# A change to a kernel

A Trainium2 kernel in Tile. Each change is traced through the code before it is run; then its result is given, and at the end why.

## The inputs

From the reference program:

~~~python
D_MODEL = 1024
BATCH = 1
SEQ = 1024
DEPTH = 2
DEC_BATCH = 1
DEC_SEQ = 1024
PAST_LEN = 128
N_EVEN = (DEPTH + 1) // 2
N_ODD = DEPTH // 2
EPS = 1e-5
D_SSD = D_MODEL
SSD_HEAD_DIM = 64
SSD_HEADS = D_SSD // SSD_HEAD_DIM
SSD_GROUPS = 2
SSD_STATE = 64
SSD_CHUNK = 128
D_CONV = 5
CONV_CH = D_SSD + 2 * SSD_GROUPS * SSD_STATE
D_ATT = D_MODEL
DA_HEAD_DIM = 64
DA_HEADS = D_ATT // (2 * DA_HEAD_DIM)
Q_BLOCK = 128
N_BUCKETS = 32
MAX_DISTANCE = 128
IN_AB = D_SSD + CONV_CH + 2 * SSD_HEADS + 4 * D_ATT
D_AB = D_SSD + D_ATT
D_S5 = D_MODEL
S5_GROUP = 16
S5_GROUPS = D_S5 // S5_GROUP
S5_STATE = 64
IN_C = 2 * D_S5
kernel_name = 'hybrid_ssd_diffattn_s5_encoder'
_first_inputs = setup_inputs
_narrow_inputs = setup_inputs
~~~

The reference program's inputs, by name, type and shape:

~~~text
x_prompt: float32 [1, 1024, 1024]
x_sample: float32 [1, 1024, 1024]
norm_w: float32 [2, 1024]
final_norm_w: float32 [1024]
rel_bias: float32 [32, 8]
w_in_ab: float32 [1, 1024, 6432]
conv_w: float32 [1, 5, 1280]
conv_b: float32 [1, 1280]
ssd_dt_bias: float32 [1, 2, 16]
ssd_A_log: float32 [1, 2, 16]
ssd_D: float32 [1, 16]
ssd_norm_w: float32 [1, 1024]
diff_lambda: float32 [1, 4, 64]
diff_subln_w: float32 [1, 128]
w_out_ab: float32 [1, 2048, 1024]
w_in_c: float32 [1, 1024, 2048]
s5_lambda_re: float32 [1, 2, 64, 64]
s5_lambda_im: float32 [1, 2, 64, 64]
s5_log_dt: float32 [1, 2, 64]
s5_B_re: float32 [1, 64, 64, 16]
s5_B_im: float32 [1, 64, 64, 16]
s5_C_re: float32 [1, 2, 64, 16, 64]
s5_C_im: float32 [1, 2, 64, 16, 64]
s5_D: float32 [1, 1024]
w_glu: float32 [1, 1024, 1024]
b_glu: float32 [1, 1024]
w_out_c: float32 [1, 1024, 1024]
~~~

## The kernel

This version passes the check below. Parts that the changes do not touch are left out, as marked.

~~~python
import math
from contextlib import ExitStack, contextmanager
import numpy as np
import concourse.bass as bass
import concourse.bacc as bacc
import concourse.tile as tile
from concourse import mybir
from concourse.bass_utils import run_bass_kernel_spmd
from concourse.masks import make_identity
F32 = mybir.dt.float32
F32R = mybir.dt.float32r
BF16 = mybir.dt.bfloat16
I32 = mybir.dt.int32
AF = mybir.ActivationFunctionType
AL = mybir.AluOpType
AX = mybir.AxisListType
PSUM = bass.MemoryType.PSUM
DRAM = bass.MemoryType.DRAM
S = 1024
D = 1024
NT = 8
H_SSD = 16
H_ATT = 8
EPS = 1e-5
VPRIO = 1000000
EVD, EVS = 5, 7
SLATE = 400
EB, ACOMB = 4, 2
HFAST = True
WB, WR = 18, 4
TOPL = 2048
Z0, X0, DT0, Q0, K0, V0, G0 = 0, 1024, 2304, 2336, 3360, 4384, 5408
BUCKET_EDGES = (8, 12, 16, 23, 32, 46, 64, 91)
def bucket_onehot():
    rel = np.arange(-1023, 1024)
    n = np.abs(rel)
    b = np.where(n < 8, n, 7 + sum((n >= e).astype(np.int64) for e in BUCKET_EDGES))
    b = b + np.where(rel > 0, 16, 0)
    oh = np.zeros((32, TOPL), np.float32)
    oh[b, np.arange(2047)] = 1.0
    return oh
class Kern:
    def __init__(self, ctx, tc, ins, outs):
        self.ctx, self.tc, self.nc = ctx, tc, tc.nc
        self.i = ins
        self.outs = outs
        self.n = 0
        self.queue = []
        self.dram = ctx.enter_context(tc.tile_pool(name="dram", bufs=1, space=DRAM))
        self.const = ctx.enter_context(tc.tile_pool(name="const", bufs=1))
        self.wp = ctx.enter_context(tc.tile_pool(name="wp", bufs=1))
        self.ap_ = ctx.enter_context(tc.tile_pool(name="actp", bufs=1))
        self.io = ctx.enter_context(tc.tile_pool(name="io", bufs=1))
        self.ps = ctx.enter_context(tc.tile_pool(name="ps", bufs=1, space=PSUM))
    def nm(self, p):
        self.n += 1
        return f"{p}_{self.n}"
    def dt_(self, shape, name, dt=F32):
        return self.dram.tile(shape, dt, tag=name, name=name)
    def ct(self, shape, name, dt=F32):
        return self.const.tile(shape, dt, tag=name, name=name)
    def psq(self):
        return self.ps.tile([128, 512], F32, tag="q", name=self.nm("q"), bufs=3)
    def psv(self):
        return self.ps.tile([128, 512], F32, tag="pv", name=self.nm("pv"), bufs=1)
    def pst(self):
        return self.ps.tile([128, 512], F32, tag="tr", name=self.nm("tr"), bufs=2)
    def psd(self):
        t = self.cur["ps"]
        return self.ps.tile([128, 512], F32, tag=t, name=self.nm(t), bufs=2)
    def hot(self):
        return self.tc.high_priority(offset=0)
    @contextmanager
    def stream(self, vec, pool=None, bufs=0):
        old = getattr(self, "cur", None)
        self.cur = dict(ps="tr" if vec else "dn", px="v" if vec else "p", ev=(pool, bufs))
        if vec:
            with self.tc.high_priority(offset=VPRIO):
                yield
        else:
            yield
        self.cur = old
    def dma(self, out, in_):
        self.nc.sync.dma_start(out=out, in_=in_)
    def mm(self, out, l, r, start, stop):
        self.nc.tensor.matmul(out, lhsT=l, rhs=r, start=start, stop=stop)
    def tt(self, out, a, b, op, eng=None):
        (eng or self.nc.vector).tensor_tensor(out=out, in0=a, in1=b, op=op)
    def stt(self, out, a, sc, b, op0, op1):
        self.nc.vector.scalar_tensor_tensor(out=out, in0=a, scalar=sc, in1=b, op0=op0, op1=op1)
    def ts(self, out, a, s1, op0, s2=None, op1=None):
        if op1 is None:
            self.nc.vector.tensor_scalar(out=out, in0=a, scalar1=s1, scalar2=None, op0=op0)
        else:
            self.nc.vector.tensor_scalar(out=out, in0=a, scalar1=s1, scalar2=s2, op0=op0, op1=op1)
    def act(self, out, in_, func=AF.Copy, **kw):
        self.nc.scalar.activation(out=out, in_=in_, func=func, **kw)
    def tp(self, out, in_, n=128):
        self.nc.tensor.transpose(out, in_, self.ident[:n, :n])
    C4 = dict(ab=2, E=3, G=2, x=2, y=4)
    def c4(self, sp, tag, shape=(128, 1024)):
        n = int(np.prod(shape[1:]))
        t = sp.tile([128, 1028 if tag == "ab" else 1024], F32, tag=tag, name=self.nm(tag), bufs=self.C4[tag])
        t = t[:shape[0], :n]
        if len(shape) == 3:
            t = t.rearrange("p (a b) -> p a b", b=shape[2])
        return t
    def rsqrt(self, pool, src, n, mul, add, extra=None, tag="rs", fast=False):
        nc = self.nc
        tag = self.cur["px"] + tag
        x = pool.tile([128, n], F32, tag=tag + "x", name=self.nm("rsx"), bufs=2)
        i_ = pool.tile([128, n], I32, tag=tag + "i", name=self.nm("rsi"), bufs=2)
        y = pool.tile([128, n], F32, tag=tag + "y", name=self.nm("rsy"), bufs=2)
        u = pool.tile([128, n], F32, tag=tag + "u", name=self.nm("rsu"), bufs=2)
# ... lines 115 to 129 left out
        for _ in range(3):
# ... lines 131 to 137 left out
    def setup(self):
# ... lines 139 to 141 left out
        def mask(name, cm, pat, base):
            t = self.ct([128, 128], name)
            nc.gpsimd.affine_select(out=t, in_=self.ones, pattern=[[pat, 128]], channel_multiplier=cm,
                                    base=base, compare_op=AL.is_ge, fill=0.0)
            return t
# ... lines 147 to 174 left out
        with self.tc.tile_pool(name="lam", bufs=1) as p:
            lq = p.tile([128, 4, 64], F32, tag="lq", name="lq")
            self.dma(lq, i["diff_lambda"].rearrange("o a b -> o (a b)").to_broadcast([128, 256]))
            pr = p.tile([128, 2, 64], F32, tag="pr", name="lpr")
            self.tt(pr, lq[:, 0::2, :], lq[:, 1::2, :], AL.mult)
            sm = p.tile([128, 2], F32, tag="sm", name="lsm")
# ... lines 181 to 185 left out
    def setup_bias(self, pool):
        nc = self.nc
        oh = pool.tile([32, TOPL], F32, tag="oh", name="oh")
        self.dma(oh, self.i["onehot"])
        rb = pool.tile([32, 8], F32, tag="rb", name="rb")
        self.dma(rb, self.i["rel_bias"])
        bh = pool.tile([8, TOPL], F32, tag="bh", name="bh")
# ... lines 193 to 203 left out
    def tick(self):
        if self.queue:
            self.queue.pop(0)()
    def load_w(self, w, c0, k0=0):
        hi, lo = [], []
        for k in range(8):
            raw = self.wp.tile([128, 512], F32, tag="raw", name=self.nm("raw"), bufs=WR)
            self.dma(raw, w[k0 + k * 128:k0 + k * 128 + 128, c0:c0 + 512])
            h = self.wp.tile([128, 512], F32R, tag="whl", name=self.nm("wh"), bufs=WB)
            l = self.wp.tile([128, 512], F32R, tag="whl", name=self.nm("wl"), bufs=WB)
            self.act(h, raw)
            self.tt(l, raw, h.bitcast(F32), AL.subtract, self.nc.gpsimd)
            hi.append(h)
            lo.append(l)
        return hi, lo
    def slots(self):
        return [[None, None], [None, None]]
    def slot(self):
        return tuple(self.ap_.tile([128, 4, 512], F32R, tag="act", name=self.nm("ac"), bufs=8)
                     for _ in range(2))
    def load_half(self, sl, th, hf):
        for kq in range(2):
            a = self.slot()
            for n, part in enumerate(a):
                self.dma(part.bitcast(F32), th[n, hf][4 * kq:4 * kq + 4].rearrange("k p t -> p k t"))
            sl[kq][hf] = a
    def load_slots(self, th):
        sl = self.slots()
        for hf in range(2):
            self.load_half(sl, th, hf)
        return sl
    def store_T(self, th, t, kq, hl):
        c = slice((t % 4) * 128, (t % 4) * 128 + 128)
        for n in range(2):
            self.dma(th[n, t // 4][4 * kq:4 * kq + 4, :, c].rearrange("k p t -> p k t"), hl[n].bitcast(F32))
    def store_split(self, src, th, t, kq, scale=1.0, wcol=None):
        hl = [self.ev(F32R).rearrange("p (k t) -> p k t", t=128) for _ in range(2)]
        self.tr_split2(src, hl[0], hl[1], slice(0, 128), scale, wcol, self.psv)
        self.store_T(th, t, kq, hl)
    def mm_fm(self, out, sl, w, cb, hf):
        hi, lo = w
        c = slice(cb * 128, cb * 128 + 128)
        for k in range(8):
            ah, al = sl[k // 4][hf]
            wh, wl = hi[k][:, c], lo[k][:, c]
            self.mm(out, wh, ah[:, k % 4, :], k == 0, False)
            self.mm(out, wh, al[:, k % 4, :], False, False)
            self.mm(out, wl, ah[:, k % 4, :], False, k == 7)
    def mm_tm(self, out, sl, w, t):
        hi, lo = w
        c = slice((t % 4) * 128, (t % 4) * 128 + 128)
        for k in range(8):
            ah, al = sl[k // 4][t // 4]
            wh, wl = hi[k], lo[k]
            self.mm(out, ah[:, k % 4, c], wh, k == 0, False)
            self.mm(out, ah[:, k % 4, c], wl, False, False)
            self.mm(out, al[:, k % 4, c], wh, False, k == 7)
    def tr_split(self, src, kq, hi, lo, cols):
        p = self.pst().rearrange("p (k t) -> p k t", t=128)
        for k in range(4):
            self.tp(p[:, k, :], src[:, (kq * 4 + k) * 128:(kq * 4 + k) * 128 + 128])
        self.split(p, hi[:, :, cols], lo[:, :, cols])
    def split(self, p, hi, lo, scale=1.0):
        self.act(hi, p, AF.Copy, scale=scale)
        if scale == 1.0:
            self.tt(lo, p, hi.bitcast(F32), AL.subtract)
        else:
            self.stt(lo, p, scale, hi.bitcast(F32), AL.mult, AL.subtract)
    def sumsq(self, x, acc, j=None):
        if j is None:
            j = self.io.tile([128, x.free_size()], BF16, tag=self.cur["px"] + "junk", name=self.nm("junk"), bufs=1)
        self.act(j, x, AF.Square, accum_out=acc)
    def small(self, n, tag="sm"):
        return self.io.tile([128, n], F32, tag=self.cur["px"] + tag, name=self.nm(tag), bufs=4)
    def tr_split2(self, src, hi, lo, cols, scale=1.0, wcol=None, ps=None):
        p = (ps or self.psd)().rearrange("p (k t) -> p k t", t=128)
        for k in range(4):
            self.tp(p[:, k, :], src[:, k * 128:k * 128 + 128])
        if wcol is None:
            self.split(p, hi[:, :, cols], lo[:, :, cols], scale)
        else:
            q = src.rearrange("p (k t) -> p k t", t=128)
            self.tt(q, p, wcol.unsqueeze(2).to_broadcast([128, 4, 128]), AL.mult)
            self.act(hi[:, :, cols], q)
            self.tt(lo[:, :, cols], q, hi[:, :, cols].bitcast(F32), AL.subtract, self.nc.gpsimd)
    def norm_first(self, sl, x, nw, p):
        wb = p.tile([128, 1024], F32, tag="wb", name="wb", bufs=1)
        self.dma(wb, nw.unsqueeze(0).to_broadcast([128, 1024]))
        jk = p.tile([128, 1024], BF16, tag="jk", name="jk", bufs=1)
        for hf in range(2):
            a = [self.slot(), self.slot()]
            sl[0][hf], sl[1][hf] = a
            xt = p.tile([128, 4, 1024], F32, tag="xt", name=self.nm("xt"), bufs=2)
            ss = p.tile([128, 4], F32, tag="ss", name=self.nm("ss"), bufs=2)
# ... lines 298 to 302 left out
            for t in range(4):
                for kq in range(2):
# ... lines 305 to 310 left out
                    self.split(q, a[kq][0][:, :, o], a[kq][1][:, :, o])
    def norm_rows(self, sl, rows, nw, r, ps=None):
        x = {}
        def load(t):
            x[t] = [self.ev(), self.ev()]
            for kq in range(2):
                self.dma(x[t][kq], rows(t)[:, kq * 512:kq * 512 + 512])
        def one(t):
            hf, c = t // 4, slice((t % 4) * 128, (t % 4) * 128 + 128)
            if t % 4 == 0:
                sl[0][hf], sl[1][hf] = self.slot(), self.slot()
            for kq in range(2):
                self.ts(x[t][kq], x[t][kq], r(t), AL.mult)
                self.tr_split2(x[t][kq], sl[kq][hf][0], sl[kq][hf][1], c, wcol=nw[:, 4 * kq:4 * kq + 4], ps=ps)
        def first(t):
            with self.tc.high_priority(offset=VPRIO):
                if t == 0:
                    load(t)
                if t < 7:
                    load(t + 1)
                one(t)
        return [lambda t=t: first(t) for t in range(8)]
    def ev(self, dt=F32):
        pool, bufs = self.cur["ev"]
        return pool.tile([128, 512], dt, tag="ev", name=self.nm("ev"), bufs=bufs)
    def silu2(self, p, out):
        th = self.ev()
        self.act(th, p, AF.Tanh, scale=0.5)
        self.stt(out, th, 1.0, p, AL.add, AL.mult)
# ... lines 340 to 362 left out
        x1 = self.dt_([1024, 1024], f"x1{s}")
# ... lines 364 to 385 left out
    def conv(self, s, d, sp, x):
        dtT = x["dtT"] = self.c4(sp, "y", (32, 1024))
        self.dma(dtT, d["xr", 10][0:32])
        for b in (8, 9, 0, 1, 2, 3, 4, 5, 6, 7):
# ... lines 390 to 401 left out
            else:
                n = "BT" if b == 8 else "CT"
                o = x[n] = sp.tile([128, 1024], F32, tag=n, name=self.nm(n), bufs=1)
                oT = x["B"] = sp.tile([128, 8, 128], F32, tag="Bt", name=self.nm("Bt"), bufs=1) if b == 8 else x["B"]
# ... lines 406 to 416 left out
    def proj_qk(self, s, sl, d):
        w = self.i["w_in_ab"][0]
        for which, c0 in (("q", Q0), ("k", K0)):
            for blk in range(2):
                ww = self.load_w(w, c0 + blk * 512)
                for cb in range(4):
                    h = blk * 4 + cb
                    for hf in range(2):
# ... lines 425 to 432 left out
                        yield 5.2
    def proj_tm(self, s, sl, d, which, c0, nxt=None):
        w = self.i["w_in_ab"][0]
        for nb in range(2):
# ... lines 437 to 457 left out
    def ssd_dt(self, x, d, sp):
        nc = self.nc
        SH = (128, 2, 8, 16)
        def t(n, shape=SH):
            return sp.tile(list(shape), F32, tag="dt_" + n, name=self.nm(n), bufs=1)
# ... lines 463 to 469 left out
        for dr in range(2):
# ... lines 471 to 476 left out
        self.act(ef, ef, AF.Exp, scale=-1.0)
# ... lines 478 to 488 left out
        for dr in range(2):
# ... lines 490 to 492 left out
        def sums(lf, lb):
            p = self.pst()
            for dr, l in ((0, lf), (1, lb)):
                self.mm(p[:, dr * 128:dr * 128 + 128], l, a[:, dr].rearrange("p c h -> p (c h)"), True, True)
            return p[:, 0:256]
# ... lines 498 to 502 left out
        for dr in range(2):
            self.tp(p[:, dr * 128:dr * 128 + 128], acs[:, dr].rearrange("p c h -> p (c h)"))
        self.act(aT[:, 0:256], p[:, 0:256])
        for dr in range(2):
# ... lines 507 to 511 left out
        pv = p.rearrange("p (d c h) -> p d c h", d=2, h=16)
        for dr in range(2):
# ... lines 514 to 517 left out
    def load_x(self, d, c, sp):
        xc = self.c4(sp, "x", (128, 16, 64))
        self.dma(xc.rearrange("p h e -> p (h e)"), d["xs"][c].rearrange("p b e -> p (b e)"))
        return xc
    def ssd_state(self, x, xc, c, dr, sp):
        xw = self.c4(sp, "y", (128, 16, 64))
        self.tt(xw, xc, x["w"][:, dr, c].unsqueeze(2).to_broadcast([128, 16, 64]), AL.mult)
        p = self.pst()
        for g in range(2):
            self.mm(p[64 * g:64 * g + 64, :], x["B"][:, c, 64 * g:64 * g + 64],
                    xw[:, 8 * g:8 * g + 8, :], True, True)
        return p
    def ssd(self, s, x, d, sp):
# ... lines 531 to 533 left out
        for c in range(7, 0, -1):
# ... lines 535 to 537 left out
            Hn = sp.tile([128, 8, 64], F32, tag="Hf", name=self.nm("Hb"), bufs=2)
# ... lines 539 to 548 left out
        for c in range(8):
            xc = self.load_x(d, c, sp)
            ct = slice(c * 128, c * 128 + 128)
            M = []
            for g in range(2):
                hs = slice(8 * g, 8 * g + 8)
                gr = slice(64 * g, 64 * g + 64)
                AB = []
# ... lines 557 to 561 left out
                E = AB[1]
# ... lines 563 to 569 left out
                P = sp.tile([128, 2, 128], F32, tag="P", name=self.nm("P"), bufs=1)
                self.tt(P[:, 0, :], cb[:, 0:128], self.UI, AL.mult)
                self.tt(P[:, 1, :], cb[:, 0:128], self.LI, AL.mult)
                G = []
# ... lines 574 to 586 left out
            if c < 7:
                Hbc = sp.tile([128, 8, 64], F32, tag="Hbl", name=self.nm("Hbl"), bufs=1)
# ... lines 589 to 611 left out
            if c < 7:
                p = self.ssd_state(x, xc, c, 0, sp)
                pv = p.rearrange("p (h e) -> p h e", e=64)
                Hn = sp.tile([128, 8, 64], F32, tag="Hf", name=self.nm("Hf"), bufs=2)
# ... lines 616 to 629 left out
    def ssd_out(self, ys, c, yf, zt, sp):
# ... lines 631 to 634 left out
        for kq in range(2):
            hl = [sp.tile([128, 4, 128], F32R, tag="yhl", name=self.nm("yhl"), bufs=2) for _ in range(2)]
# ... lines 637 to 645 left out
    def head(self, s, h, d, hp):
# ... lines 647 to 649 left out
        for m in (1, 0):
            Kt[m] = hp.tile([128, 1024], F32R, tag="K", name=self.nm("K"), bufs=3)
# ... lines 652 to 655 left out
        V = {}
        for n in ("vh", "vl"):
            for q in range(2):
                v = hp.tile([128, 4, 128], F32R, tag="V", name=self.nm("V"), bufs=4)
                self.dma(v.bitcast(F32), d[n, nb][q * 4:q * 4 + 4, :, hc].rearrange("k p e -> p k e"))
                V[n, q] = v
        s0 = hp.tile([128, 8], F32, tag="s0", name=self.nm("s0"), bufs=2)
        for half in range(2):
            oall = hp.tile([128, 4, 128], F32, tag="oall", name=self.nm("oall"), bufs=2)
            ssq = hp.tile([128, 4], F32, tag="ssq", name=self.nm("ssq"), bufs=2)
            gt = hp.tile([128, 4, 128], F32, tag="gt", name=self.nm("gt"), bufs=2)
            w0 = 512 if half == 0 else 0
            Tb = hp.tile([128, 1408], F32, tag=f"Tb{half}", name=self.nm("Tb"), bufs=1)
            self.dma(Tb, bass.AP(tensor=tk.tensor, offset=tk.offset + 127 + w0, ap=[[TOPL - 1, 128], [1, 1408]]))
            self.dma(gt, d["g", nb][half * 4:half * 4 + 4, :, hc].rearrange("k p e -> p k e"))
            for blk in range(2):
                b = half * 2 + blk
                qc = slice(b * 256, b * 256 + 256)
                Q = []
                for m in range(2):
                    q = hp.tile([128, 256], F32R, tag=f"Q{m}", name=self.nm("Q"), bufs=2)
# ... lines 677 to 680 left out
                Ql = hp.tile([64, 2, 256], F32R, tag="Ql", name=self.nm("Ql"), bufs=2)
                self.dma(Ql.bitcast(F32), d["q", h][1, :, qc].rearrange("(m p) t -> p m t", m=2))
                wT = {}
                for q in range(2):
                    for n in ("h", "l"):
                        wT[n, q] = hp.tile([128, 4, 256], F32R, tag="wT", name=self.nm("wT"), bufs=4)
                for t2 in range(2):
                    t = b * 2 + t2
                    cq = slice(t2 * 128, t2 * 128 + 128)
                    E = []
                    st = hp.tile([128, 8], F32, tag="st", name=self.nm("st"), bufs=4)
                    for m in (1, 0):
                        e = hp.tile([128, 1024], F32, tag="e", name=self.nm("e"), bufs=EB)
# ... lines 694 to 727 left out
                oT = hp.tile([128, 256], F32, tag="oT", name=self.nm("oT"), bufs=1)
# ... lines 729 to 739 left out
    def head_out(self, ya, h, half, oall, ssq, s0, gt, hp):
        s2 = hp.tile([128, 4], F32, tag="s2", name=self.nm("s2"), bufs=2)
# ... lines 742 to 747 left out
        py = self.psv()
        for t4 in range(4):
# ... lines 750 to 754 left out
    def flush(self):
        if self.pending is not None:
            next(self.pending, None)
    def out0(self, s, d, part, x, sl1=None):
        sl = self.load_slots(d[("ys", "ya")[part]])
        if part == 1:
            ss = self.io.tile([128, 2, 8], F32, tag="oss", name=self.nm("oss"), bufs=2)
# ... lines 762 to 788 left out
    def s5_setup(self, p):
        nc, i = self.nc, self.i
        def t(n, shape, dt=F32, bufs=1):
            return p.tile(list(shape), dt, tag="m_" + n, name=self.nm(n), bufs=bufs)
        def by_pair(src_ps, dst):
            for gp in range(2):
                for dr in range(2):
                    nc.vector.tensor_copy(
                        out=dst[64 * gp:64 * gp + 64, dr, :].rearrange("p (a b) -> p a b", a=2),
                        in_=src_ps[:, dr * 64:dr * 64 + 64].rearrange("p (a g b) -> p a g b", a=2, g=2)[:, :, gp, :])
# ... lines 799 to 810 left out
        for gp in range(2):
# ... lines 812 to 815 left out
        def v():
            k[0] += 1
            return t(f"v{k[0]}", (128, 2, 32))
        mag, th, r, n = v(), v(), v(), v()
# ... lines 820 to 822 left out
        MG = 12582912.0
# ... lines 824 to 832 left out
        q2, sn, cs = v(), v(), v()
        self.tt(q2, r, r, AL.mult)
        def poly(out, co):
            self.ts(out, q2, co[0], AL.mult)
            for c in co[1:]:
                self.stt(out, out, c, q2, AL.add, AL.mult)
# ... lines 839 to 842 left out
        for _ in range(2):
# ... lines 844 to 848 left out
        pw = [t("pwr", (128, 2, 32, 9)), t("pwi", (128, 2, 32, 9))]
        nc.gpsimd.memset(pw[0][:, :, :, 0], 1.0)
        nc.gpsimd.memset(pw[1][:, :, :, 0], 0.0)
        ar, ai = pw[0][:, :, :, 1], pw[1][:, :, :, 1]
        self.tt(ar, mag, cs, AL.mult)
        self.tt(ai, mag, sn, AL.mult)
        t1, t2 = v(), v()
        for e in range(2, 9):
            br, bi = pw[0][:, :, :, e - 1], pw[1][:, :, :, e - 1]
            self.tt(t1, br, ar, AL.mult)
            self.tt(t2, bi, ai, AL.mult)
            self.tt(pw[0][:, :, :, e], t1, t2, AL.subtract)
            self.tt(t1, br, ai, AL.mult)
            self.tt(t2, bi, ar, AL.mult)
            self.tt(pw[1][:, :, :, e], t1, t2, AL.add)
        self.a8 = self.ct([128, 2, 2, 2, 16, 2], "a8")
        for dr in range(2):
            for a in range(2):
                pr = slice(16 * a, 16 * a + 16)
                for x in range(2):
                    nc.vector.tensor_copy(out=self.a8[:, a, 0, x, :, dr], in_=pw[0][:, dr, pr, 8])
                nc.vector.tensor_copy(out=self.a8[:, a, 1, 0, :, dr], in_=pw[1][:, dr, pr, 8])
                self.ts(self.a8[:, a, 1, 1, :, dr], pw[1][:, dr, pr, 8], -1.0, AL.mult)
# ... lines 872 to 874 left out
        self.tt(den, den, t1, AL.add)
        nc.vector.reciprocal(out=den, in_=den)
        self.ts(nr, ar, -1.0, AL.add)
        self.tt(t1, nr, lr, AL.mult)
        self.tt(t2, ai, li, AL.mult)
        self.tt(cr, t1, t2, AL.add)
        self.tt(cr, cr, den, AL.mult)
        self.tt(t1, ai, lr, AL.mult)
        self.tt(t2, nr, li, AL.mult)
        self.tt(ci, t1, t2, AL.subtract)
        self.tt(ci, ci, den, AL.mult)
# ... lines 886 to 909 left out
        tb = t("tb", (128, 32, 16))
        for dr in range(2):
# ... lines 912 to 934 left out
        self.MIN = [self.dt_([128, 2, 4, 128], f"MIN{k_}") for k_ in range(16)]
        self.MOUT = [self.dt_([128, 4, 4, 128], f"MOUT{k_}") for k_ in range(8)]
        NP = 4
        for q in range(32 // NP):
# ... lines 939 to 941 left out
                def pwk(x, lo, n, rev):
                    ap = pw[x][:, dr, pr, lo:lo + n]
                    if rev:
                        ap = ap[:, :, ::-1]
                    return ap.unsqueeze(3).to_broadcast([128, NP, n, 16])
# ... lines 947 to 985 left out
            for qq in range(NP // 2):
# ... lines 987 to 998 left out
                if qi % 8 == 0:
                    KA = t("KA", (128, 8, 240), bufs=2)
                KS = KA[:, qi % 8]
# ... lines 1002 to 1010 left out
        self.T = [self.dt_([16, 128, 2, 128], f"T{a}") for a in range(2)]
# ... lines 1012 to 1017 left out
    def proj_1(self, s, d, sl):
        for blk in range(4):
            ww = self.load_w(self.i["w_in_c"][0], blk * 512)
            for t in range(8):
                p = self.psd()
                self.mm_tm(p, sl, ww, t)
                o = self.ev()
                rows = slice(t * 128, t * 128 + 128)
                with self.hot():
                    if blk < 2:
# ... lines 1028 to 1030 left out
                if blk < 2:
                    self.dma(d["u", blk][rows], o)
                else:
                    self.dma(d["zc", blk - 2][rows], o)
                self.tick()
    def s5_in(self, s, a, d, sp):
        u = sp.tile([128, 32, 8, 16], F32, tag="u", name=self.nm("u"), bufs=1)
        for t in range(8):
            r = self.ev()
            self.dma(r, d["u", a].rearrange("(c t) f -> t c f", t=8)[t])
            self.nc.vector.tensor_copy(out=u[:, :, t, :], in_=r.rearrange("p (g c) -> p g c", c=16))
        U = u.rearrange("p g t c -> p g (t c)")
        for q in range(8):
            p = self.pst()
            for k in range(4):
                self.tp(p[:, k * 128:k * 128 + 128], U[:, 4 * q + k, :])
            self.act(U[:, 4 * q:4 * q + 4, :].rearrange("p g x -> p (g x)"), p)
            yield 0.5
        return U
    def s5_state(self, s, a, U, sp):
        nc = self.nc
        X = sp.tile([128, 2, 16, 2, 129], F32, tag="X", name=self.nm("X"), bufs=1)
        nc.gpsimd.memset(X[:, :, :, 0, 0], 0.0)
        nc.gpsimd.memset(X[:, :, :, 1, 128], 0.0)
        for gi in range(16):
            if gi % 2 == 0:
                m2 = sp.tile([128, 2, 4, 128], F32, tag="mio", name=self.nm("mi"), bufs=3)
                self.dma(m2, self.MIN[8 * a + gi // 2])
            mi = m2[:, gi % 2]
            p = self.psq().rearrange("p (x c) -> p x c", c=128)
            for gp in range(2):
                for x in range(4):
                    self.mm(p[64 * gp:64 * gp + 64, x, :], mi[:, x, 64 * gp:64 * gp + 64], U[:, 16 * gp + gi, :],
                            True, True)
            for dr in range(2):
                self.act(X[:, :, gi, dr, (1 - dr):(1 - dr) + 128], p[:, 2 * dr:2 * dr + 2, :])
            yield 1.0
        tb = sp.tile([128, 2, 2, 32], F32, tag="tb", name=self.nm("tb"), bufs=1)
        tv = tb.rearrange("p y x (g d) -> p y (x g) d", d=2)
        Xv = X.rearrange("p x g d c -> p (x g) (d c)")
        av = self.a8[:, a].rearrange("p y x g d -> p y (x g) d")
        def at(c):
            return Xv[:, :, c + 1:129 + 127 - c + 1:129 + 126 - 2 * c]
        for c in range(1, 127):
            old, new = at(c - 1), at(c)
            self.tt(tv, old.unsqueeze(1).to_broadcast([128, 2, 32, 2]), av, AL.mult)
            self.tt(new, new, tv[:, 0], AL.add)
            new = new.rearrange("p (x g) d -> p x g d", x=2)
            self.tt(new, new, tb[:, 1, ::-1, :].rearrange("p x (g d) -> p x g d", d=2), AL.add)
            if c % 4 == 3:
                yield 3.0
        return X
    def s5_out(self, s, a, U, X, d, sp):
        hrow = d["h"][a].rearrange("(c t) f -> c t f", t=8)
        for q in range(2):
            hb = {}
            for q4 in range(2):
                ps = [self.psq(), self.psq()]
                for k in range(4):
                    gi = q * 8 + q4 * 4 + k
                    if k % 2 == 0:
                        mo = sp.tile([128, 2, 4, 128], F32, tag="mio", name=self.nm("mo"), bufs=3)
                        self.dma(mo, self.MOUT[4 * a + gi // 4][:, gi % 4:gi % 4 + 2])
                        tm = sp.tile([128, 2, 2, 128], F32, tag="tm", name=self.nm("tm"), bufs=2)
                        self.dma(tm, self.T[a][gi:gi + 2].rearrange("g k b c -> k g b c"))
                    for gp in range(2):
                        rr = slice(64 * gp, 64 * gp + 64)
                        o = ps[gp].rearrange("p (t g c) -> p g t c", t=8, c=16)[:, k]
                        self.mm(o, U[:, 16 * gp + gi, :], tm[:, k % 2, gp, :], True, False)
                        for dr in range(2):
                            for ri in range(2):
                                self.mm(o, X[rr, ri, gi, dr, dr:dr + 128], mo[rr, k % 2, 2 * dr + ri, :], False,
                                        dr == 1 and ri == 1)
                for gp in range(2):
                    p = ps[gp]
                    w, h = self.ev(), self.ev()
                    self.act(w, p, AF.Square)
                    self.ts(w, w, 0.044715, AL.mult, 1.0, AL.add)
                    self.tt(w, w, p, AL.mult)
                    self.act(w, w, AF.Tanh, scale=math.sqrt(2.0 / math.pi))
                    self.stt(h, w, 1.0, p, AL.add, AL.mult)
                    hb[gp, q4] = h = h.rearrange("p (t x) -> p t x", t=8)
                    f0 = gp * 256 + q * 128 + q4 * 64
                    self.dma(hrow[:, :, f0:f0 + 64], h)
                yield 4.3
            for gp in range(2):
                kf = a * 4 + gp * 2 + q
                for hf in range(2):
                    p = self.pst()
                    for t4 in range(4):
                        for q4 in range(2):
                            self.mm(p[64 * q4:64 * q4 + 64, t4 * 128:t4 * 128 + 128], hb[gp, q4][:, hf * 4 + t4, :],
                                    self.ident, True, True)
                    hl = [self.ev(F32R), self.ev(F32R)]
                    self.split(p, hl[0], hl[1], 0.5)
                    for n in range(2):
                        self.dma(d["hg"][n, hf][kf], hl[n].bitcast(F32))
            yield 1.0
    def glu(self, s, d, big=None):
        sl = self.load_slots(d["hg"])
        ex = big or self.cur["ev"][0]
        ld = lambda: (ex.tile([128, 512], F32, tag="ld", name=self.nm("ld"), bufs=6) if big else self.ev())
        sy = None
        if big:
            sy = [[tuple(big.tile([128, 4, 512], F32R, tag="yc", name=self.nm("yc"), bufs=8) for _ in range(2))
                   for _ in range(2)] for _ in range(2)]
        late = []
        def store(y, t, nb):
            if big:
                c = slice((t % 4) * 128, (t % 4) * 128 + 128)
                self.tr_split2(y, sy[nb][t // 4][0], sy[nb][t // 4][1], c, 0.125, ps=self.psv)
            else:
                self.store_split(y, d["yc"], t, nb, 0.125)
        for nb in range(2):
            bg = ld()
            self.dma(bg, self.i["b_glu"][0:1, nb * 512:nb * 512 + 512].to_broadcast([128, 512]))
            ww = self.load_w(self.i["w_glu"][0], nb * 512)
            hrow = d["h"][nb].rearrange("(c t) f -> t c f", t=8)
            zrow = d["zc", nb].rearrange("(c t) f -> t c f", t=8)
            for t in range(8):
                h2, zc = ld(), ld()
                self.dma(h2, hrow[t])
                self.dma(zc, zrow[t])
                self.tt(h2, h2, zc, AL.mult, self.nc.gpsimd)
                p = self.psd()
                self.mm_tm(p, sl, ww, t)
                if late:
                    store(*late.pop())
                y = zc
                self.tt(y, p, bg, AL.add)
                self.act(y, y, AF.Tanh, scale=0.5)
                self.stt(y, y, 1.0, h2, AL.add, AL.mult)
                late.append((y, t, nb))
        store(*late.pop())
        return sy
    def out1(self, s, d, out, sl=None):
        sl = sl or self.load_slots(d["yc"])
        rows = d["x1"].rearrange("(c t) f -> t c f", t=8)
        orow = out.rearrange("(c t) f -> t c f", t=8)
        ss = self.io.tile([128, 8, 2], F32, tag="fss", name=self.nm("fss"), bufs=2)
# ... lines 1171 to 1197 left out
    @staticmethod
    def result(g):
        while True:
            try:
                next(g)
            except StopIteration as e:
                return e.value
    @staticmethod
    def drain(g):
        for _ in g:
            pass
    def run(self):
# ... lines 1210 to 1212 left out
        def work(name, side="left"):
            return tc.tile_pool(name=name, bufs=1, side=side, reuse_waits="tile")
        def D0(s, sl, nxt=None):
            self.proj_fm(s, sl, d[s])
            for which, c0 in (("z", Z0), ("qk", 0), ("v", V0), ("g", G0)):
                if which == "qk":
                    self.drain(self.proj_qk(s, sl, d[s]))
                else:
                    self.proj_tm(s, sl, d[s], which, c0, nxt if which == "g" else None)
            self.queue += nxt or []
        @contextmanager
        def P(bufs, pool):
            with self.stream(False, pool, bufs):
                yield
        def V(name, f, bufs=0):
            with self.stream(True), work(name) as sp:
                self.cur["ev"] = (sp, bufs)
                f(sp)
        def ST(sp):
            self.setup_bias(sp)
        def MS(sp):
            self.drain(self.s5_setup(sp))
        def SS(s):
            def f(sp):
                x = {}
                self.drain(self.conv(s, d[s], sp, x))
                self.ssd_dt(x, d[s], sp)
                self.drain(self.ssd(s, x, d[s], sp))
            return f
        def HH(s):
            def f(sp):
                self.pending = None
                for h in range(8):
                    self.drain(self.head(s, h, d[s], sp))
                self.flush()
                self.flush()
            return f
        def S5(s):
            def f(sp):
                for a in range(2):
                    g = self.s5_in(s, a, d[s], sp)
                    U = self.result(g)
                    X = self.result(self.s5_state(s, a, U, sp))
                    self.drain(self.s5_out(s, a, U, X, d[s], sp))
            return f
        rx = self.ct([128, 8], "rx")
        def NR(sp):
            ss = sp.tile([128, 8], F32, tag="ss", name="ss1", bufs=1)
            for t in range(8):
                xt = sp.tile([128, 1024], F32, tag="x", name=self.nm("xt"), bufs=3)
                jk = sp.tile([128, 1024], BF16, tag="jk", name=self.nm("jk"), bufs=1)
                self.dma(xt, xs[1][t * 128:t * 128 + 128, :])
                self.sumsq(xt, ss[:, t:t + 1], jk)
            self.nc.vector.tensor_copy(out=rx, in_=self.rsqrt(sp, ss, 8, 1.0 / D, EPS, fast=True))
        def NF(sp):
            self.norm_first(sl0, xs[0], self.i["norm_w"][0], sp)
        sl0, sl1, h0, h1 = (self.slots() for _ in range(4))
        self.ident = self.ct([128, 128], "ident")
        make_identity(self.nc, self.ident)
        V("nf", NF)
        with tc.high_priority(offset=-SLATE):
            self.setup()
        V("nr", NR)
        with work("evd", "right") as ep:
            with P(EVD, ep):
                D0(0, sl0, self.norm_rows(sl1, lambda t: xs[1][t * 128:t * 128 + 128, :], self.nw[:, 0, :],
                                           lambda t: rx[:, t:t + 1]))
            V("bias", ST)
            V("msetup", MS)
            V("ssd0", SS(0))
# ... lines 1283 to 1303 left out
def build(nc, names_shapes, out_shapes):
    ins = {n: nc.dram_tensor(f"in_{n}_dram", sh, F32, kind="ExternalInput").ap() for n, sh in names_shapes}
    outs = [nc.dram_tensor(f"out_{i}_dram", sh, F32, kind="ExternalOutput").ap()
            for i, sh in enumerate(out_shapes)]
    with tile.TileContext(nc, schedule_with_timeline_sim=True) as tc:
        with ExitStack() as ctx:
            k = Kern(ctx, tc, ins, [o[0] for o in outs])
            k.run()
    return k
def kernel(**inputs):
    nc = bacc.Bacc("TRN2", target_bir_lowering=False, num_devices=1)
    arrays = {n: np.ascontiguousarray(a) for n, a in inputs.items()}
    arrays["onehot"] = bucket_onehot()
    build(nc, [(n, a.shape) for n, a in arrays.items()], [(1, S, D), (1, S, D)])
    nc.finalize()
    r = run_bass_kernel_spmd(nc, [{f"in_{n}_dram": a for n, a in arrays.items()}], core_ids=[0])
    return r.results[0]["out_0_dram"], r.results[0]["out_1_dram"]
~~~

## The check

Each version is built for the chip and then run in the instruction-level simulator with its race detector on. The run must end, and the outputs must be finite and agree with the reference within bounds. A version can fail by a data race, a semaphore race, a deadlock, NaN or inf, wrong values, a read of memory that it has not written, or a refusal by the build. The simulator fills memory that was never written with NaN and refuses most reads of bytes that still belong to an earlier tile. Tile gives a tile its slot at its first write; tiles of one tag take their slots in the order in which the code first writes them, while other ready work may be reordered; a deadlock over slots is found when the kernel is built. The race detector takes semaphore waits and drains, with what follows from them, as order. Queue order serves between TensorE's matmuls and transposes, except in the row-tile case below; on another engine it does not order a compute instruction's write after an earlier compute instruction's read, whatever the distance. It also counts as data races, when nothing orders them, two engines on one PSUM bank and 32-partition quadrant, reads included; two matmuls from different row tiles of one tiling mode into one bank and quadrant; and two Pool instructions in which different Q7 cores both read or both write the same 16 partitions, the cores being counted from each operand's start partition. A wait on an engine's compute instruction covers its earlier compute instructions. Most reads of SBUF or PSUM bytes last written under another tensor's name are refused, padding included.

## Change 1, to the kernel above

~~~diff
--- before.py
+++ after.py
@@ -29,6 +29,9 @@
 HFAST = True
 WB, WR = 18, 4
 TOPL = 2048
+TENG = (0, 1)
+SENG = (0, 1, 1, 0, 0)
+MB, TB, BB, HB, XB, INK = 3, 3, 3, 3, 3, 4
 Z0, X0, DT0, Q0, K0, V0, G0 = 0, 1024, 2304, 2336, 3360, 4384, 5408
 BUCKET_EDGES = (8, 12, 16, 23, 32, 46, 64, 91)
 def bucket_onehot():
@@ -861,14 +864,17 @@
             self.tt(t1, br, ai, AL.mult)
             self.tt(t2, bi, ar, AL.mult)
             self.tt(pw[1][:, :, :, e], t1, t2, AL.add)
-        self.a8 = self.ct([128, 2, 2, 2, 16, 2], "a8")
-        for dr in range(2):
-            for a in range(2):
-                pr = slice(16 * a, 16 * a + 16)
-                for x in range(2):
-                    nc.vector.tensor_copy(out=self.a8[:, a, 0, x, :, dr], in_=pw[0][:, dr, pr, 8])
-                nc.vector.tensor_copy(out=self.a8[:, a, 1, 0, :, dr], in_=pw[1][:, dr, pr, 8])
-                self.ts(self.a8[:, a, 1, 1, :, dr], pw[1][:, dr, pr, 8], -1.0, AL.mult)
+        self.r8 = self.ct([128, 2, 32], "r8")
+        self.tt(self.r8, mag, mag, AL.mult)
+        for _ in range(2):
+            self.tt(self.r8, self.r8, self.r8, AL.mult)
+        self.w8 = [self.ct([128, 2, 32], f"w8{x}") for x in range(2)]
+        c8, s8 = self.w8
+        for k_ in range(3):
+            self.tt(t2, sn, cs, AL.mult)
+            self.tt(cs, sn, sn, AL.mult)
+            self.ts(c8 if k_ == 2 else cs, cs, -2.0, AL.mult, 1.0, AL.add)
+            self.ts(s8 if k_ == 2 else sn, t2, 2.0, AL.mult)
         den, nr, cr, ci = v(), v(), v(), v()
         self.tt(den, lr, lr, AL.mult)
         self.tt(t1, li, li, AL.mult)
@@ -1033,99 +1039,148 @@
                 else:
                     self.dma(d["zc", blk - 2][rows], o)
                 self.tick()
-    def s5_in(self, s, a, d, sp):
-        u = sp.tile([128, 32, 8, 16], F32, tag="u", name=self.nm("u"), bufs=1)
+    def s5_turns(self, p):
+        self.TAB = self.dt_([128, 32, 2, 2, 128], "TAB")
+        for dr in range(2):
+            for a in range(4):
+                pr = slice(8 * a, 8 * a + 8)
+                eng = TENG[dr] and self.nc.gpsimd or self.nc.vector
+                tab = p.tile([128, 2, 8, 128], F32, tag=f"tab{dr}", name=self.nm("tab"), bufs=2)
+                tmp = p.tile([128, 2, 8, 64], F32, tag=f"tmp{dr}", name=self.nm("tmp"), bufs=1)
+                T = tab if dr == 0 else tab[:, :, :, ::-1]
+                for x in range(2):
+                    self.act(T[:, x, :, 0], self.w8[x][:, dr, pr])
+                n = 1
+                while n < 128:
+                    wr, wi = (T[:, x, :, n - 1].unsqueeze(2).to_broadcast([128, 8, n]) for x in range(2))
+                    br, bi = T[:, 0, :, 0:n], T[:, 1, :, 0:n]
+                    u, v = tmp[:, 0, :, 0:n], tmp[:, 1, :, 0:n]
+                    orr, oi = T[:, 0, :, n:2 * n], T[:, 1, :, n:2 * n]
+                    self.tt(u, bi, wi, AL.mult, eng)
+                    self.tt(orr, br, wr, AL.mult, eng)
+                    self.tt(orr, orr, u, AL.subtract, eng)
+                    self.tt(v, bi, wr, AL.mult, eng)
+                    self.tt(oi, br, wi, AL.mult, eng)
+                    self.tt(oi, oi, v, AL.add, eng)
+                    n *= 2
+                for x in range(2):
+                    self.dma(self.TAB[:, pr, x, dr, :], tab[:, x])
+    def s5_in(self, a, q, d, sp):
+        u = sp.tile([128, 16, 8, 16], F32, tag="u", name=self.nm("u"), bufs=2)
+        rows = d["u", a].rearrange("(c t) (g f) -> t c g f", t=8, g=2)
         for t in range(8):
-            r = self.ev()
-            self.dma(r, d["u", a].rearrange("(c t) f -> t c f", t=8)[t])
-            self.nc.vector.tensor_copy(out=u[:, :, t, :], in_=r.rearrange("p (g c) -> p g c", c=16))
+            r = self.ev()[:, 0:256]
+            self.dma(r.rearrange("p (g f) -> p g f", g=2), rows[t][:, :, q * 128:q * 128 + 128])
+            self.tt_copy(u[:, :, t, :], r.rearrange("p (g c) -> p g c", c=16))
         U = u.rearrange("p g t c -> p g (t c)")
-        for q in range(8):
+        for x in range(4):
             p = self.pst()
             for k in range(4):
-                self.tp(p[:, k * 128:k * 128 + 128], U[:, 4 * q + k, :])
-            self.act(U[:, 4 * q:4 * q + 4, :].rearrange("p g x -> p (g x)"), p)
-            yield 0.5
+                self.tp(p[:, k * 128:k * 128 + 128], U[:, 4 * x + k, :])
+            self.act(U[:, 4 * x:4 * x + 4, :].rearrange("p g x -> p (g x)"), p)
         return U
-    def s5_state(self, s, a, U, sp):
+    def tt_copy(self, o, i):
+        self.nc.gpsimd.tensor_copy(out=o, in_=i)
+    def s5_pair(self, pg, k, U, sp):
         nc = self.nc
-        X = sp.tile([128, 2, 16, 2, 129], F32, tag="X", name=self.nm("X"), bufs=1)
-        nc.gpsimd.memset(X[:, :, :, 0, 0], 0.0)
-        nc.gpsimd.memset(X[:, :, :, 1, 128], 0.0)
-        for gi in range(16):
-            if gi % 2 == 0:
-                m2 = sp.tile([128, 2, 4, 128], F32, tag="mio", name=self.nm("mi"), bufs=3)
-                self.dma(m2, self.MIN[8 * a + gi // 2])
-            mi = m2[:, gi % 2]
-            p = self.psq().rearrange("p (x c) -> p x c", c=128)
+        mi = sp.tile([128, 4, 128], F32, tag="mi", name=self.nm("mi"), bufs=MB)
+        self.dma(mi, self.MIN[pg // 2][:, pg % 2])
+        tab = sp.tile([128, 2, 2, 128], F32, tag="tab", name=self.nm("tab"), bufs=TB)
+        self.dma(tab, self.TAB[:, pg])
+        p = self.pst()
+        for gp in range(2):
+            for x in range(4):
+                self.mm(p[64 * gp:64 * gp + 64, x * 128:x * 128 + 128], mi[:, x, 64 * gp:64 * gp + 64],
+                        U[:, 8 * gp + k, :], True, True)
+        b = sp.tile([128, 2, 2, 128], F32, tag="b", name=self.nm("b"), bufs=BB)
+        m = sp.tile([128, 2, 2, 128], F32, tag="m", name=self.nm("m"), bufs=BB)
+        cs, sn = (tab[:, x].unsqueeze(2).to_broadcast([128, 2, 2, 128]) for x in range(2))
+        G, E = nc.gpsimd, SENG
+        e = lambda i: G if E[i] else None
+        if E[0]:
+            self.act(b.rearrange("p d r c -> p (d r c)"), p)
+            pv = b
+        else:
+            pv = p.rearrange("p (d r c) -> p d r c", d=2, r=2)
+        self.tt(m, pv, sn, AL.mult, e(0))
+        self.tt(b, pv, cs, AL.mult, e(0))
+        self.tt(b[:, :, 0], b[:, :, 0], m[:, :, 1], AL.add, e(1))
+        self.tt(b[:, :, 1], b[:, :, 1], m[:, :, 0], AL.subtract, e(1))
+        for dr in range(2):
+            r8 = self.r8[:, dr, pg:pg + 1].to_broadcast([128, 128])
+            for x in range(2):
+                o, i = m[:, dr, x], b[:, dr, x]
+                if dr == 1:
+                    o, i = o[:, ::-1], i[:, ::-1]
+                nc.vector.tensor_tensor_scan(out=o, data0=r8, data1=i, initial=0.0, op0=AL.mult, op1=AL.add)
+        X = self.X[pg % len(self.X)]
+        self.tt(b, m, sn, AL.mult, e(2))
+        self.tt(m, m, cs, AL.mult, e(3))
+        x0, x1 = (X[:, x, 1:257].rearrange("p (d c) -> p d c", d=2) for x in range(2))
+        self.tt(x0, m[:, :, 0], b[:, :, 1], AL.subtract, e(4))
+        self.tt(x1, m[:, :, 1], b[:, :, 0], AL.add, e(4))
+        return X
+    def s5_unit(self, a, q, U, d, sp, between):
+        hq = [sp.tile([128, 8, 128], F32, tag="hq", name=self.nm("hq"), bufs=HB) for _ in range(2)]
+        for k in range(8):
+            gi = q * 8 + k
+            pg = a * 16 + gi
+            X = self.s5_pair(pg, k, U, sp)
+            if k % 4 == 0:
+                ps = [self.psq(), self.psq()]
+            mo = sp.tile([128, 4, 128], F32, tag="mo", name=self.nm("mo"), bufs=MB)
+            self.dma(mo, self.MOUT[pg // 4][:, pg % 4])
+            tm = sp.tile([128, 2, 128], F32, tag="tm", name=self.nm("tm"), bufs=MB)
+            self.dma(tm, self.T[a][gi])
             for gp in range(2):
-                for x in range(4):
-                    self.mm(p[64 * gp:64 * gp + 64, x, :], mi[:, x, 64 * gp:64 * gp + 64], U[:, 16 * gp + gi, :],
-                            True, True)
-            for dr in range(2):
-                self.act(X[:, :, gi, dr, (1 - dr):(1 - dr) + 128], p[:, 2 * dr:2 * dr + 2, :])
-            yield 1.0
-        tb = sp.tile([128, 2, 2, 32], F32, tag="tb", name=self.nm("tb"), bufs=1)
-        tv = tb.rearrange("p y x (g d) -> p y (x g) d", d=2)
-        Xv = X.rearrange("p x g d c -> p (x g) (d c)")
-        av = self.a8[:, a].rearrange("p y x g d -> p y (x g) d")
-        def at(c):
-            return Xv[:, :, c + 1:129 + 127 - c + 1:129 + 126 - 2 * c]
-        for c in range(1, 127):
-            old, new = at(c - 1), at(c)
-            self.tt(tv, old.unsqueeze(1).to_broadcast([128, 2, 32, 2]), av, AL.mult)
-            self.tt(new, new, tv[:, 0], AL.add)
-            new = new.rearrange("p (x g) d -> p x g d", x=2)
-            self.tt(new, new, tb[:, 1, ::-1, :].rearrange("p x (g d) -> p x g d", d=2), AL.add)
-            if c % 4 == 3:
-                yield 3.0
-        return X
-    def s5_out(self, s, a, U, X, d, sp):
+                rr = slice(64 * gp, 64 * gp + 64)
+                o = ps[gp].rearrange("p (t k c) -> p k t c", t=8, k=4)[:, k % 4]
+                self.mm(o, U[:, 8 * gp + k, :], tm[:, gp, :], True, False)
+                for dr in range(2):
+                    for ri in range(2):
+                        self.mm(o, X[rr, ri, 130 * dr:130 * dr + 128], mo[rr, 2 * dr + ri, :], False,
+                                dr == 1 and ri == 1)
+            if k % 4 == 3:
+                for gp in range(2):
+                    w = self.ev()
+                    self.act(w, ps[gp], AF.Square, scale=math.sqrt(0.044715))
+                    self.stt(w, w, 1.0, ps[gp], AL.add, AL.mult)
+                    self.act(w, w, AF.Tanh, scale=math.sqrt(2.0 / math.pi))
+                    self.stt(hq[gp][:, :, (k - 3) * 16:(k + 1) * 16], w.rearrange("p (t f) -> p t f", t=8), 1.0,
+                             ps[gp].rearrange("p (t f) -> p t f", t=8), AL.add, AL.mult)
+            for f in between.pop(k, ()):
+                f()
         hrow = d["h"][a].rearrange("(c t) f -> c t f", t=8)
-        for q in range(2):
-            hb = {}
-            for q4 in range(2):
-                ps = [self.psq(), self.psq()]
-                for k in range(4):
-                    gi = q * 8 + q4 * 4 + k
-                    if k % 2 == 0:
-                        mo = sp.tile([128, 2, 4, 128], F32, tag="mio", name=self.nm("mo"), bufs=3)
-                        self.dma(mo, self.MOUT[4 * a + gi // 4][:, gi % 4:gi % 4 + 2])
-                        tm = sp.tile([128, 2, 2, 128], F32, tag="tm", name=self.nm("tm"), bufs=2)
-                        self.dma(tm, self.T[a][gi:gi + 2].rearrange("g k b c -> k g b c"))
-                    for gp in range(2):
-                        rr = slice(64 * gp, 64 * gp + 64)
-                        o = ps[gp].rearrange("p (t g c) -> p g t c", t=8, c=16)[:, k]
-                        self.mm(o, U[:, 16 * gp + gi, :], tm[:, k % 2, gp, :], True, False)
-                        for dr in range(2):
-                            for ri in range(2):
-                                self.mm(o, X[rr, ri, gi, dr, dr:dr + 128], mo[rr, k % 2, 2 * dr + ri, :], False,
-                                        dr == 1 and ri == 1)
-                for gp in range(2):
-                    p = ps[gp]
-                    w, h = self.ev(), self.ev()
-                    self.act(w, p, AF.Square)
-                    self.ts(w, w, 0.044715, AL.mult, 1.0, AL.add)
-                    self.tt(w, w, p, AL.mult)
-                    self.act(w, w, AF.Tanh, scale=math.sqrt(2.0 / math.pi))
-                    self.stt(h, w, 1.0, p, AL.add, AL.mult)
-                    hb[gp, q4] = h = h.rearrange("p (t x) -> p t x", t=8)
-                    f0 = gp * 256 + q * 128 + q4 * 64
-                    self.dma(hrow[:, :, f0:f0 + 64], h)
-                yield 4.3
-            for gp in range(2):
-                kf = a * 4 + gp * 2 + q
-                for hf in range(2):
-                    p = self.pst()
-                    for t4 in range(4):
-                        for q4 in range(2):
-                            self.mm(p[64 * q4:64 * q4 + 64, t4 * 128:t4 * 128 + 128], hb[gp, q4][:, hf * 4 + t4, :],
-                                    self.ident, True, True)
-                    hl = [self.ev(F32R), self.ev(F32R)]
-                    self.split(p, hl[0], hl[1], 0.5)
-                    for n in range(2):
-                        self.dma(d["hg"][n, hf][kf], hl[n].bitcast(F32))
-            yield 1.0
+        for gp in range(2):
+            f0 = gp * 256 + q * 128
+            self.dma(hrow[:, :, f0:f0 + 128], hq[gp])
+        def late(gp, hf):
+            kf = a * 4 + gp * 2 + q
+            p = self.pst()
+            for t4 in range(4):
+                self.tp(p[:, t4 * 128:t4 * 128 + 128], hq[gp][:, hf * 4 + t4, :])
+            hl = [self.ev(F32R), self.ev(F32R)]
+            self.split(p, hl[0], hl[1], 0.5)
+            for n in range(2):
+                self.dma(d["hg"][n, hf][kf], hl[n].bitcast(F32))
+        return [lambda gp=gp, hf=hf: late(gp, hf) for gp in range(2) for hf in range(2)]
+    def s5(self, d, sp):
+        self.X = [sp.tile([128, 2, 258], F32, tag=f"X{x}", name=self.nm("X"), bufs=1) for x in range(XB)]
+        for X in self.X:
+            for x in range(2):
+                self.nc.gpsimd.memset(X[:, :, 257 * x:257 * x + 1], 0.0)
+        U = self.s5_in(0, 0, d, sp)
+        late = []
+        for un in range(4):
+            nxt = []
+            between = {1 + i: [f] for i, f in enumerate(late)}
+            if un < 3:
+                between.setdefault(INK, []).append(lambda: nxt.append(self.s5_in((un + 1) // 2, (un + 1) % 2, d, sp)))
+            late = self.s5_unit(un // 2, un % 2, U, d, sp, between)
+            if nxt:
+                U = nxt[0]
+        for f in late:
+            f()
     def glu(self, s, d, big=None):
         sl = self.load_slots(d["hg"])
         ex = big or self.cur["ev"][0]
@@ -1249,11 +1304,7 @@
             return f
         def S5(s):
             def f(sp):
-                for a in range(2):
-                    g = self.s5_in(s, a, d[s], sp)
-                    U = self.result(g)
-                    X = self.result(self.s5_state(s, a, U, sp))
-                    self.drain(self.s5_out(s, a, U, X, d[s], sp))
+                self.s5(d[s], sp)
             return f
         rx = self.ct([128, 8], "rx")
         def NR(sp):
@@ -1279,6 +1330,7 @@
                                            lambda t: rx[:, t:t + 1]))
             V("bias", ST)
             V("msetup", MS)
+            V("turns", self.s5_turns)
             V("ssd0", SS(0))
             V("head0", HH(0))
             with P(EVD, ep):
~~~

### Trace

1. The diff, hunk by hunk.
- Constants: `TENG = (0, 1)`, `SENG = (0, 1, 1, 0, 0)`, buffer counts of 3, `INK` = 4.
- `s5_setup`: const `a8` removed; consts `r8`, `w80`, `w81` [128, 2, 32] added; `cs`, `sn`, `t2` overwritten in place.
- `s5_turns` (new): DRAM `TAB`, tags `tab0`/`tab1` (bufs 2), `tmp0`/`tmp1`, on VectorE and GpSimd.
- `s5_in`: `u` [128, 16, 8, 16] bufs 2, `ev`, PSUM `tr`, GpSimd copy.
- `s5_pair`: tags `mi`, `tab`, `b`, `m`; PSUM moves from `q` to `tr`; scans; tiles `X0`..`X2`.
- `s5_unit`: tags `hq`, `mo`, `tm`, `ev`; PSUM `q`; `late` transposes into `tr`.
- `s5`, `run`: memsets of `X`, the unit loop, `V("turns", ...)`.

2. Angle doubling. Trip 0: `t2 = sn*cs`, `cs = sn*sn`, `cs = 1 - 2cs`, `sn = 2*t2`, giving 2θ. Trip 2 writes `c8`, `s8` at 8θ. `r8` is squared three times: mag^8. `ar`, `ai` are computed before this; the following lines use `lr`, `li`, `ar`, `ai` and rewrite `t1`, `t2` before reading. The product r8·w8 equals the old `pw[..., 8]`.

3. `s5_turns`. Entry 0 is w. n=1: entry 1 = w·w. n=2: entries 2..3 = entries 0..1 × w². n=64: entries 64..127, `tmp` width 64 fits. So T[j] = w^(j+1); for dr=1 `tab[c]` = w^(128−c). Reads lie in 0:n, writes in n:2n. All 128 columns are written before the DMA. GpSimd operands are SBUF, on 128 partitions from 0, so each core keeps its own 16. SBUF: 2×2×8 KiB + 2×4 KiB = 40 KiB. dr × a × x covers all of `TAB`.

4. Recurrence. `b0 = Br·cs + Bi·sn`, `b1 = Bi·cs − Br·sn` is B·conj(T). The scan gives m[c] = r8·m[c−1] + b[c]; multiplying by T gives Σ r8^(c−j) w^(c−j) B[j] forward, and for dr=1 T[c]·conj(T[j]) = w^(j−c), scanned reversed. `x0 = mr·cs − mi·sn`, `x1 = mi·cs + mr·sn` is that product. The broadcast `tab[:, x].unsqueeze(2)` indexes [p, d, r, c] as `pv` does.

5. `X` columns. Forward chunk c sits at 1+c, backward at 129+c; memsets zero 0 and 257. dr=0 reads 0:128 (zero, forward 0..126); dr=1 reads 130:258 (backward 1..127, zero). This matches the old shifts, and every byte read has a writer under the same tile.

6. Engines and PSUM in `s5_pair`. `E[0]` = 0: VectorE reads `p`, one PSUM input each. e(1), e(2) are GpSimd on SBUF `b`, `m`, `sn`. `self.tt(b, m, sn)` on GpSimd reads `m`, then VectorE overwrites `m`; Tile puts the semaphore. The two matmul groups write partitions 0..63 and 64..127 from full-height operands, each `True, True`.

7. Indices. `rows[t][:, :, q*128:...]` gives `u` group 8·gp + k = old group 16·gp + 8q + k, so `U[:, 8*gp + k]` agrees. `MIN[pg//2][:, pg%2]` equals the old `MIN[8a + gi//2][gi%2]`; `MOUT[pg//4][:, pg%4]` likewise. `T[a][gi]` is [128, 2, 128]. `hq` columns 0:64 (k=3) and 64:128 (k=7) land at `gp*256 + q*128`. `Square` with scale √0.044715 yields 0.044715p², so the gelu is unchanged.

8. Accumulation in `ps`. Group k%4 opens with start, clearing the bank's bits; the earlier group is already closed in program order and its data stays. gp=0 uses rows 0..63 into `ps[0]`, gp=1 rows 64..127 into `ps[1]`: different row tiles, different tiles. Two live of 3 `q` slots; `ps` of k=0..3 is released by the gelu at k=3, which depends on no later allocation.

9. Tag `hq`, `HB` = 3. Tiles A0, A1 (unit 0), B0, B1 (unit 1), C0, C1. Slots come at first write, the `stt` at k=3. A0, A1 take slots 1, 2. B0 at unit 1, k=3 takes slot 3. B1 needs a freed slot. `between` maps k=1, 2, 3, 4 to late(0,0), (0,1), (1,0), (1,1). A0's last reader is late(0,1), issued after k=2, ahead of k=3. So A0 is released and B1 takes its slot. In unit 2, C0 takes A1's slot (freed at unit 1, k=4) and C1 takes B0's (freed at unit 2, k=2). Unit 3 repeats; the final `for f in late` allocates no `hq`. Three slots suffice.

10. Does late(1,1) at k=4 survive `setdefault(INK, [])`? For un=1, 2 key 4 holds late[3] and `s5_in` is appended; for un=0 it is created; for un=3 only late[3]. All four run, and `nxt[0]` is set by k=4.

11. Tag `u`, bufs 2. U0 is read through unit 0, k=7; U1 is first written at unit 0, k=4. U2 is first written at unit 1, k=4, when U0 is finished. Each transpose group reads 4 groups of `U` into PSUM, then `act` writes the same 4 back; both are tracked dependencies.

12. Tag `tr`, bufs 2, and `ev`. Each `p` is written, consumed and released by instructions that need no later `tr` tile. `late` holds two `ev` tiles, `w` and `r` one each; the old code held six (four `h`, two `hl`). The buffer count is in omitted lines of `run`. `mi`, `tab`, `b`, `m`, `mo`, `tm` live one trip. `X[pg % 3]` is rewritten after tracked matmul reads.

13. Space per partition, in KiB: `u` 16, `X` 3×2064 B ≈ 6.1, `mi` 6, `tab` 6, `b` 6, `m` 6, `mo` 6, `tm` 3, `hq` 12: about 67. Old: `u` 16, `X` 33,024 B ≈ 32.3, `mio` 12, `tm` 4, `tb` 0.5: about 65. Growth is near 2 KiB; the neighbouring pools are left out, so the total cannot be formed.

14. Legality. The transposes in `late` take [128, 128] fp32 SBUF inputs into a 512-column bank. The scan operands all start at partition 0, with a stride-0 `data0` and reversed views; on builder limits for those patterns the Trainium skill does not say. The access patterns have at most three free dims.

15. w^128 builds through 7 doublings on fp32, error near 128 times the base error, and the angle is rotated out and back by the same table.

16. Weighing. Indices, shifts and the rotation agree with the old recurrence; no printed line gives a fault. The tightest place is B1's first write into `hq` with three slots, closed by `between = {1 + i: [f] ...}`, which retires A0 at k=2. Residual risks are a refusal over SBUF space or the scan's operand patterns. The forecast is a pass.

Verdict before the run: it passes the check (chance of passing: 70 in 100).

### Result

The version passed the check.

## Why change 1 passed

A near version failed with a data race:

~~~text
PsumBankConflict: PSUM bank conflict (core 0): PE WRITE(q_5504_27615) and the earlier PE WRITE(q_5504_27615) both use PSUM bank 0, partitions 0-31, and nothing orders them: the earlier instruction is PE instruction #11138 and engine PE is only synchronized with PE instructions through #11113. PSUM collision: two Tensor Engine matmuls from different row tiles (stationary operands at SBUF partitions 0 and 64, tiling mode 64x128) write the same PSUM bank quadrant (partitions 0-127 and 0-127) without ordering. The PE array runs different row tiles of one tiling mode concurrently; on trn2 this is NRT error 1004 (PSUM_COLLISION) at 4 or more fp32 columns per matmul and silently wrong sums at 1-2 c [cut]
~~~

From that version to this one:

~~~diff
--- before.py
+++ after.py
@@ -1127,6 +1127,6 @@
             pg = a * 16 + gi
             X = self.s5_pair(pg, k, U, sp)
-            if k % 2 == 0:
-                ps = self.psq()
+            if k % 4 == 0:
+                ps = [self.psq(), self.psq()]
             mo = sp.tile([128, 4, 128], F32, tag="mo", name=self.nm("mo"), bufs=MB)
             self.dma(mo, self.MOUT[pg // 4][:, pg % 4])
@@ -1135,5 +1135,5 @@
             for gp in range(2):
                 rr = slice(64 * gp, 64 * gp + 64)
-                o = ps.rearrange("p (g t k c) -> p g k t c", g=2, t=8, k=2)[:, gp, k % 2]
+                o = ps[gp].rearrange("p (t k c) -> p k t c", t=8, k=4)[:, k % 4]
                 self.mm(o, U[:, 8 * gp + k, :], tm[:, gp, :], True, False)
                 for dr in range(2):
@@ -1141,15 +1141,12 @@
                         self.mm(o, X[rr, ri, 130 * dr:130 * dr + 128], mo[rr, 2 * dr + ri, :], False,
                                 dr == 1 and ri == 1)
-            if k % 2 == 1:
-                w = self.ev()
-                self.act(w, ps, AF.Square, scale=math.sqrt(0.044715))
-                self.stt(w, w, 1.0, ps, AL.add, AL.mult)
-                self.act(w, w, AF.Tanh, scale=math.sqrt(2.0 / math.pi))
+            if k % 4 == 3:
                 for gp in range(2):
-                    c = slice(gp * 256, gp * 256 + 256)
-                    f = slice((k - 1) * 16, (k + 1) * 16)
-                    self.stt(hq[gp][:, :, f],
-                             w[:, c].rearrange("p (t f) -> p t f", t=8), 1.0,
-                             ps[:, c].rearrange("p (t f) -> p t f", t=8), AL.add, AL.mult)
+                    w = self.ev()
+                    self.act(w, ps[gp], AF.Square, scale=math.sqrt(0.044715))
+                    self.stt(w, w, 1.0, ps[gp], AL.add, AL.mult)
+                    self.act(w, w, AF.Tanh, scale=math.sqrt(2.0 / math.pi))
+                    self.stt(hq[gp][:, :, (k - 3) * 16:(k + 1) * 16], w.rearrange("p (t f) -> p t f", t=8), 1.0,
+                             ps[gp].rearrange("p (t f) -> p t f", t=8), AL.add, AL.mult)
             for f in between.pop(k, ()):
                 f()
~~~

The most exposed place is the output accumulation in `s5_unit`. For each `gp` the state matmuls take the stationary operand `X[rr, ri, 130 * dr:130 * dr + 128]` with `rr = slice(64 * gp, 64 * gp + 64)`: partitions 0 to 63 for gp=0, 64 to 127 for gp=1. These are two row tiles, and each writes all 128 output partitions.

The rule comes from the Trainium skill, page "PSUM — Partial Sum Buffer": different row tiles must not write one bank at the same time, and software has to keep them apart. The message states the same rule, and the check does not accept queue order there.

The near version took one tile, `ps = self.psq()`, and split its 512 columns by `gp` (2 × 8 × 2 × 16). Both row tiles wrote one bank, in disjoint columns. The message names two PE writes to `q_5504_27615`, with stationary operands at partitions 0 and 64, tiling mode 64x128; likely a gp=0 and a gp=1 state matmul.

This version has `ps = [self.psq(), self.psq()]` and writes `ps[gp]`. A [128, 512] fp32 tile is 2 KiB per partition, a whole bank, so each row tile has its own. The earlier `s5_out` was protected by the same line. Behaviour on the chip: not run.

The trace in hindsight. Step 8 decided it: rows 0..63 into `ps[0]`, rows 64..127 into `ps[1]`, "different row tiles, different tiles". Step 3's "Reads lie in 0:n" is too narrow, without harm: `self.tt(orr, orr, u, AL.subtract, eng)` and `self.tt(oi, oi, v, AL.add, eng)` read n:2n back in place. Step 16 ranked the three `hq` slots as the tightest place; the near version shows that without the bank split of step 8 the check fails. The result settles the open doubts: SBUF space (step 13, total not formed), the scan's stride-0 and reversed operands (step 14), the `ev` count (step 12) and precision (step 15, an estimate). Steps 2, 7, 12 and 13 rested partly on left-out lines: the later uses of `cs` and `sn`, the layouts of `MIN`, `MOUT` and `T`, and the pools in `run`.

To carry over. When matmuls of one tiling mode whose operands start at different partitions (here 0 and 64, 64 rows each) are regrouped into PSUM tiles, check that no two row tiles write one bank and quadrant with nothing to order them; disjoint columns of one bank and quadrant do not keep them apart.
